# A change to a kernel

A Trainium2 kernel in Tile for eight cores. Each change is traced through the code before it is run; then its result is given, and at the end why.

## The inputs

From the reference program:

~~~python
D_MODEL = 1024
BATCH = 1
SEQ = 512
DEPTH = 1
N_MEM = 256
GDN_HEADS = 8
GDN_DK = 128
GDN_DV = 128
GDN_KW = GDN_HEADS * GDN_DK
GDN_VW = GDN_HEADS * GDN_DV
SHORT_CONV = 4
CHUNK = 64
CONV_CH = D_MODEL
CONV_WIDTH = 31
XATTN_HEADS = 4
XATTN_HD = D_MODEL // XATTN_HEADS
D_FF = 2816
QKV_W = 2 * GDN_KW + GDN_VW
IN_SIZES = (QKV_W, GDN_VW, GDN_HEADS, GDN_HEADS, 2 * CONV_CH, 2 * D_MODEL)
IN_WIDTH = QKV_W + GDN_VW + 2 * GDN_HEADS + 2 * CONV_CH + 2 * D_MODEL
DN_ALPHA = (2 * DEPTH) ** 0.25
DN_BETA = (8 * DEPTH) ** -0.25
LN_EPS = 1e-5
RMS_EPS = 1e-6
kernel_name = "hybrid_gdn_conformer_deepnorm_block"
_first_inputs = setup_float32
_narrow_inputs = setup_float32
~~~

The reference program's inputs, by name, type and shape, before any split over the cores:

~~~text
x: bfloat16 [1, 512, 1024]
mem: bfloat16 [1, 256, 1024]
ffn1_wg: bfloat16 [1, 1024, 2816]
ffn1_wu: bfloat16 [1, 1024, 2816]
ffn1_wd: bfloat16 [1, 2816, 1024]
ln1_g: bfloat16 [1, 1024]
ln1_b: bfloat16 [1, 1024]
w_in: bfloat16 [1, 1024, 8208]
gdn_conv_qkv: bfloat16 [1, 4, 3072]
gdn_a_log: bfloat16 [1, 8]
gdn_dt_bias: bfloat16 [1, 8]
gdn_norm_g: bfloat16 [1, 128]
w_gdn_out: bfloat16 [1, 1024, 1024]
conv_dw_w: bfloat16 [1, 31, 1024]
conv_dw_b: bfloat16 [1, 1024]
conv_ln_g: bfloat16 [1, 1024]
conv_ln_b: bfloat16 [1, 1024]
w_conv_out: bfloat16 [1, 1024, 1024]
b_conv_out: bfloat16 [1, 1024]
w_mix_out: bfloat16 [1, 1024, 1024]
ln2_g: bfloat16 [1, 1024]
ln2_b: bfloat16 [1, 1024]
w_xq: bfloat16 [1, 1024, 1024]
w_xkv: bfloat16 [1, 1024, 2048]
w_xo: bfloat16 [1, 1024, 1024]
ln3_g: bfloat16 [1, 1024]
ln3_b: bfloat16 [1, 1024]
ffn2_wg: bfloat16 [1, 1024, 2816]
ffn2_wu: bfloat16 [1, 1024, 2816]
ffn2_wd: bfloat16 [1, 2816, 1024]
ln4_g: bfloat16 [1, 1024]
ln4_b: bfloat16 [1, 1024]
~~~

## The kernel

This version passes the check below. Parts that the changes do not touch are left out, as marked.

~~~python
import concourse.bass as bass
from concourse import mybir
BF = mybir.dt.bfloat16
F32 = mybir.dt.float32
AF = mybir.ActivationFunctionType
ALU = mybir.AluOpType
AX = mybir.AxisListType
G8 = [list(range(8))]
ALPHA = 2.0 ** 0.25
A_HI = 1.1875
A_LO = ALPHA - A_HI
ALL = ("core_a", "core_b", "hbm")
H4 = ("core_a", "core_b")
SET_EL = "natural_log_exp_and_others"
SET_SI = "silu_and_others"
def input_shard_spec():
    return {
        "mem": (None, "hbm", None),
        "ffn1_wg": (None, None, ALL),
        "ffn1_wu": (None, None, ALL),
        "ffn1_wd": (None, ALL, None),
        "ffn2_wg": (None, None, ALL),
# ... lines 23 to 31 left out
def kernel(tc, ins, outs):
    nc = tc.nc
    out = outs[0]
    V, S, P, T = nc.vector, nc.scalar, nc.gpsimd, nc.tensor
    sp = nc.sync.partition_id()
    vp = nc.vector.partition_id()
    with tc.sbuf_pool(name="c", bufs=1) as cp, tc.sbuf_pool(name="s", bufs=1) as sb, \
            tc.psum_pool(name="p", bufs=1) as pp:
        def mm(o, l, r, st=True, en=True):
            T.matmul(o, l, r, start=st, stop=en, skip_group_check=True)
        def ps(name, w=512, tag="ps", bufs=6):
            return pp.tile([128, w], F32, name=name, tag=tag, bufs=bufs)
        def sbt(shape, dt, name, tag=None, bufs=1):
            return sb.tile(shape, dt, name=name, tag=tag or name, bufs=bufs)
        def after(load, ins_, why):
            tc.add_manual_dep(load.ins, ins_.ins.name,
                              mybir.DependencyInfo(mybir.DependencyClass.Sync, mybir.DependencyReason.DATA),
                              reason=why)
        gate = {"on": None, "hist": [], "depth": 0}
        def D(out, in_):
            i = nc.sync.dma_start(out=out, in_=in_)
            if gate["on"] is not None:
                after(i, gate["on"], "gate")
            if gate["depth"]:
                h = gate["hist"]
                if len(h) >= gate["depth"]:
                    after(i, h[-gate["depth"]], "depth")
                h.append(i)
            return i
        zw = cp.tile([128, 512], BF, name="zw")
        V.memset(zw[:], 0.0)
        ident = cp.tile([128, 128], BF, name="ident")
        P.memset(ident[:], 0.0)
        P.affine_select(out=ident[:], in_=ident[:], compare_op=ALU.not_equal, fill=1.0, base=0,
                        pattern=[[-1, 128]], channel_multiplier=1)
        wq_ = ps("warm", tag="acc", bufs=2)
        for _ in range(7):
# ... lines 69 to 78 left out
            def gu(h):
                D(out=wg[:, 2 * h:2 * h + 2, :], in_=gs[:, 2 * h:2 * h + 2, :])
                D(out=wu[:, 2 * h:2 * h + 2, :], in_=us[:, 2 * h:2 * h + 2, :])
            def dn():
                for j, n_ in ((0, 128), (1, 128), (2, 96)):
                    D(out=wd[:n_, j, :], in_=wds[128 * j:128 * j + n_, :])
# ... lines 85 to 90 left out
        rowsA = cp.tile([128, 128], BF, name="rowsA")
        rowsB = cp.tile([16, 128], BF, name="rowsB")
        V.memset(rowsA[:], 0.0)
        col = {}
        off = 0
        for n in ("ln1_g", "ln1_b", "conv_ln_g", "conv_ln_b", "b_conv_out", "ln2_g", "ln2_b",
                  "ln3_g", "ln3_b", "ln4_g", "ln4_b"):
            D(out=rowsA[off:off + 8, :], in_=ins[n][0].rearrange("(c p) -> c p", p=128))
            col[n] = off
            off += 8
        for n in ("conv_dw_b", "gdn_norm_g"):
            D(out=rowsA[off:off + 1, :], in_=ins[n][0:1, :])
            col[n] = off
            off += 1
        D(out=rowsA[off:off + 31, :], in_=ins["conv_dw_w"][0])
        col["dw"] = off
        off += 31
        for j in range(3):
            D(out=rowsB[4 * j:4 * j + 4, :], in_=ins["gdn_conv_qkv"][0][:, bass.ds(sp * 128 + 1024 * j, 128)])
        ad = cp.tile([1, 2], BF, name="ad")
        D(out=ad[:, 0:1], in_=ins["gdn_a_log"][:, :])
        D(out=ad[:, 1:2], in_=ins["gdn_dt_bias"][:, :])
        apre = sbt([128, 8192], BF, "apre", tag="D16")
        mem = apre[:, 0:1024]
        D(out=mem, in_=ins["mem"][0])
        aw = sbt([128, 4, 2048], BF, "aw", tag="B16")
        wxq = aw[:, 0, :].rearrange("p (k n) -> p k n", k=8)
        wxk = aw[:, 1, :].rearrange("p (k n) -> p k n", k=8)
        wxv = aw[:, 2, :].rearrange("p (k n) -> p k n", k=8)
# ... lines 120 to 124 left out
        for h in range(2):
            k4 = slice(4 * h, 4 * h + 4)
            D(out=wxk[:, k4, :], in_=kvs[:, k4, bass.ds(hoff, 256)])
        for h in range(2):
            k4 = slice(4 * h, 4 * h + 4)
            D(out=wxv[:, k4, :], in_=kvs[:, k4, bass.ds(hoff + 1024, 256)])
        for h in range(2):
            k4 = slice(4 * h, 4 * h + 4)
            D(out=wxq[:, k4, :], in_=xqs[:, k4, :])
        for h in range(2):
            D(out=wxo[:, h, :], in_=xos[:, h, :])
        wv = ins["w_in"][0].rearrange("(k p) n -> p k n", p=128)
        win = {}
        winall = sbt([128, 8, 8, 128], BF, "winall", tag="C16")
        wab = sbt([128, 8, 16], BF, "wab")
        woff = {"k": 1024, "q": 0, "v": 2048, "lin": 4112, "gate": 5136, "ga": 6160, "gc": 7184, "z": 3072}
        def load_win(n):
            win[n] = winall[:, len(win), :, :]
            for h in range(2):
                k4 = slice(4 * h, 4 * h + 4)
                D(out=win[n][:, k4, :], in_=wv[:, k4, bass.ds(sp * 128 + woff[n], 128)])
        load_win("k")
        D(out=wab[:], in_=wv[:, :, 4096:4112])
        load_win("q")
        load_win("v")
        def load_sq(n, tag):
            w = sbt([128, 8, 1024], BF, n, tag=tag)
            src = ins[n][0].rearrange("(k p) n -> p k n", p=128)
            for k in range(8):
                D(out=w[:, k, :], in_=src[:, k, :])
            return w
        ones = cp.tile([128, 128], BF, name="ones")
        V.memset(ones[:], 1.0)
        id2 = cp.tile([2, 2], F32, name="id2")
        V.tensor_copy(id2[:], ident[0:2, 0:2])
        identh = cp.tile([128, 128], BF, name="identh")
        V.tensor_scalar(out=identh[:], in0=ident[:], scalar1=0.5, scalar2=None, op0=ALU.mult)
        idah = cp.tile([128, 128], BF, name="idah")
        V.tensor_scalar(out=idah[:], in0=ident[:], scalar1=A_HI, scalar2=None, op0=ALU.mult)
        idal = cp.tile([128, 128], BF, name="idal")
        V.tensor_scalar(out=idal[:], in0=ident[:], scalar1=A_LO, scalar2=None, op0=ALU.mult)
        inv1024 = cp.tile([128, 128], BF, name="inv1024")
        V.memset(inv1024[:], 1.0 / 1024)
        inv128 = cp.tile([128, 128], BF, name="inv128")
        V.memset(inv128[:], 1.0 / 128)
        c128 = cp.tile([128, 128], BF, name="c128")
        V.memset(c128[:], 128.0)
        eps = cp.tile([128, 4], F32, name="eps")
# ... lines 173 to 176 left out
        def tri(name, dt, op, cm=1):
            t_ = cp.tile([128, 128], dt, name=name)
            P.memset(t_[:], 1.0)
            P.affine_select(out=t_[:], in_=t_[:], compare_op=op, fill=0.0, base=0,
                            pattern=[[-cm, 128]], channel_multiplier=cm)
            return t_
        xT = sbt([128, 8, 512], BF, "xT", tag="bigX")
        Fm = ((0, 128), (1, 128), (2, 96))
        def ffn_gu(n, w, rhs, pre=None):
            wg, wu, _ = w
            g = [ps(f"{n}g{j}") for j in range(3)]
            u = [ps(f"{n}u{j}") for j in range(3)]
            for k in range(8):
                if pre:
                    pre(k)
                for j, m in Fm:
                    mm(g[j][:m, :], wg[:, k, 128 * j:128 * j + m], rhs(k), k == 0, k == 7)
                    mm(u[j][:m, :], wu[:, k, 128 * j:128 * j + m], rhs(k), k == 0, k == 7)
            hT = sbt([128, 3, 512], BF, n + "hT", tag="hT")
            for j, m in Fm:
                sg = sbt([128, 512], BF, f"{n}sg{j}", tag="sg", bufs=2)
                S.activation(sg[:m, :], g[j][:m, :], AF.Silu)
                V.tensor_tensor(out=hT[:m, j, :], in0=sg[:m, :], in1=u[j][:m, :], op=ALU.mult)
            return hT
        def xpre(c):
            q = ps(f"xt{c}", tag="acc", bufs=2)
            for t in range(4):
                mm(q[:, 128 * t:128 * t + 128], xin[:, t, 128 * c:128 * c + 128], ident[:])
            V.tensor_copy(xT[:, c, 0:256], q[:, 0:256])
            S.copy(xT[:, c, 256:512], q[:, 256:512])
# ... lines 207 to 209 left out
        colA = cp.tile([128, 128], F32, name="colA")
        colB = cp.tile([128, 12], F32, name="colB")
        adc = cp.tile([128, 2], F32, name="adc")
        dg4 = cp.tile([128, 12, 128], BF, name="dg4")
        dg31 = cp.tile([128, 31, 128], BF, name="dg31")
        full = {}
        def params():
            q = ps("parq", tag="acc", bufs=2)
            mm(q[:, 0:128], rowsA[:], ident[:])
            mm(q[:, 128:140], rowsB[0:12, :], ident[0:12, 0:12])
            mm(q[:, 140:142], ones[0:1, :], ad[:])
            V.tensor_copy(colA[:], q[:, 0:128])
            V.tensor_copy(colB[:], q[:, 128:140])
            V.tensor_copy(adc[:], q[:, 140:142])
        def expand(n):
            t_ = cp.tile([128, 8, 64], BF, name="full_" + n)
            P.tensor_copy(t_[:], colA[:, col[n]:col[n] + 8].unsqueeze(2).to_broadcast([128, 8, 64]))
            full[n] = t_
        def ffn_out(n, w, hT, res, mid=None, post=None):
            wd = w[2]
            R = [sbt([128, 8, 128], BF, f"{n}R{j}", tag=f"R{j}") for j in range(4)]
            acc = ps(n + "acc", tag="acc", bufs=2)
            mm(acc[:], idah[:], res[:].rearrange("p c t -> p (c t)"), True, False)
            mm(acc[:], idal[:], res[:].rearrange("p c t -> p (c t)"), False, False)
            st = sbt([128, 8, 2, 64], BF, n + "xbs", tag="xbs")
            stp = ps(n + "stp", tag="acc", bufs=2)
            with tc.collective(replica_groups=G8, shared_outs=[r[:] for r in R], sems=4) as cc:
                for j in range(4):
                    pj = sbt([128, 8, 2, 64], BF, f"{n}P{j}", tag=f"P{j}")
                    for cj in range(2):
                        c = 2 * j + cj
                        o = ps(f"{n}o{c}")
                        for kk, m in Fm:
                            mm(o[:], wd[:m, kk, 128 * c:128 * c + 128], hT[:m, kk, :], kk == 0, kk == 2)
                        ov = o[:].rearrange("p (s t) -> p s t", s=8)
                        if cj:
                            V.tensor_copy(pj[:, :, cj, :], ov)
                        else:
                            S.copy(pj[:, :, cj, :], ov)
                    cc.remote_dma_broadcast_einops(R[j][:], pj[:].rearrange("p s c t -> p s (c t)"),
                                                   remote_sem=cc.sems[j], rearrange="R p S f -> S p R f")
                trig = cc.last_trigger
                if post:
                    post(trig)
                for j in range(4):
                    cc.wait_inc(cc.sems[j], 16, acquire=[R[j][:]])
                    for r in range(8):
                        mm(acc[:, 128 * j:128 * j + 128], identh[:], R[j][:, r, :], False, j == 3 and r == 7)
                    stats_piece(n, acc, st, stp, j)
            return acc, st, stp
        def stats_piece(n, acc, st, stp, j, w=2):
            a = acc[:, 64 * w * j:64 * w * (j + 1)].rearrange("p (c t) -> p c t", c=w)
            V.tensor_copy(st[:, w * j:w * j + w, 0, :], a)
            S.activation(st[:, w * j:w * j + w, 1, :], a, AF.Square)
            for c in range(w * j, w * j + w):
                mm(stp[:, 0:128], inv1024[:], st[:, c, :, :], c == 0, c == 7)
        def norm(n, x, stp, g, b, tag="x_b", halves=2, emit=None):
            mean = sbt([128, 64], F32, n + "mean", tag="mean")
            m2 = sbt([128, 64], F32, n + "m2", tag="m2")
            rs = sbt([128, 64], BF, n + "rs", tag="rs")
            V.tensor_copy(mean[:], stp[:, 0:64])
            S.activation(m2[:], stp[:, 0:64], AF.Square)
            V.tensor_tensor(out=m2[:], in0=stp[:, 64:128], in1=m2[:], op=ALU.subtract)
            V.tensor_scalar(out=m2[:], in0=m2[:], scalar1=0.0, scalar2=None, op0=ALU.max)
            S.activation(m2[:], m2[:], AF.Ln, bias=eps[:, 2:3])
            S.activation(rs[:], m2[:], AF.Exp, scale=-0.5)
            xc = sbt([128, 8, 64], BF, n + "xc", tag="xc")
            V.tensor_tensor(out=xc[:], in0=x, in1=mean[:].unsqueeze(1).to_broadcast([128, 8, 64]), op=ALU.subtract)
            V.tensor_tensor(out=xc[:], in0=xc[:], in1=full[g][:], op=ALU.mult)
            y = sbt([128, 8, 64], BF, n + "yb", tag=tag, bufs=2)
            w = 8 // halves
            for h in range(halves):
                c = slice(w * h, w * h + w)
                V.tensor_tensor(out=y[:, c, :], in0=xc[:, c, :], in1=rs[:].unsqueeze(1).to_broadcast([128, w, 64]),
                                op=ALU.mult)
                V.tensor_tensor(out=y[:, c, :], in0=y[:, c, :], in1=full[b][:, c, :], op=ALU.add)
                if emit:
                    emit(h, y)
            return y
        def norm_gather(n, acc, stp, g, b, tag):
            d = sbt([128, 2, 8, 256], BF, n + "all", tag=tag)
            with tc.collective(replica_groups=G8, shared_outs=[d[:, 0], d[:, 1]], sems=2) as cc:
                def emit(h, y):
                    cc.remote_dma_broadcast_einops(
                        d[:, h], y[:, 4 * h:4 * h + 4, :].rearrange("p c t -> p (c t)"),
                        remote_sem=cc.sems[h], repeat="R p f -> S p R f")
                y = norm(n, acc[:].rearrange("p (c t) -> p c t", c=8), stp, g, b, emit=emit)
                trig = cc.last_trigger
                for h in range(2):
                    cc.wait_inc(cc.sems[h], 16, acquire=[d[:, h]])
            dv = d[:].rearrange("p h r (k t) -> p h r k t", k=4)
            return y, (lambda k: dv[:, k // 4, :, k % 4, :]), trig
        Gl = sbt([128, 8, 128], BF, "Gl")
        VOl = sbt([128, 1024], BF, "VOl")
        def attn_pre():
            memT = apre[:, 1024:2048].rearrange("p (c t) -> p c t", c=8)
            for h in range(2):
                q = ps(f"memT{h}")
                for c in range(4):
                    mm(q[:, 128 * c:128 * c + 128], mem[:, 512 * h + 128 * c:512 * h + 128 * c + 128], ident[:])
                S.copy(memT[:, 4 * h:4 * h + 4, :], q[:].rearrange("p (c t) -> p c t", c=4))
            kv = apre[:, 2048:2560].rearrange("p (c t) -> p c t", c=4)
            q = ps("kvps")
            for i in range(4):
                w = wxk if i < 2 else wxv
                for k in range(8):
                    mm(q[:, 128 * i:128 * i + 128], w[:, k, 128 * (i % 2):128 * (i % 2) + 128], memT[:, k, :],
                       k == 0, k == 7)
            V.tensor_copy(kv, q[:].rearrange("p (c t) -> p c t", c=4))
            wqT = apre[:, 4096:6144].rearrange("p (d t) -> p d t", d=2)
            for d in range(2):
                for h in range(2):
                    q = ps(f"wqT{d}{h}")
                    for c in range(4):
                        mm(q[:, 128 * c:128 * c + 128], wxq[:, 4 * h + c, 128 * d:128 * d + 128], ident[:])
                    if h:
                        S.copy(wqT[:, d, 512 * h:512 * h + 512], q[:])
                    else:
                        V.tensor_copy(wqT[:, d, 512 * h:512 * h + 512], q[:])
            for h in range(2):
                q = ps(f"Gp{h}")
                for c in range(4):
                    for d in range(2):
                        mm(q[:, 128 * c:128 * c + 128], wqT[:, d, 512 * h + 128 * c:512 * h + 128 * c + 128],
                           kv[:, d, :], d == 0, d == 1)
                S.copy(Gl[:, 4 * h:4 * h + 4, :], q[:].rearrange("p (c t) -> p c t", c=4))
            for h in range(2):
                q = ps(f"VOp{h}")
                for d in range(2):
                    mm(q[:], kv[:, 2 + d, :], wxo[:, d, 512 * h:512 * h + 512], d == 0, d == 1)
                V.tensor_copy(VOl[:, 512 * h:512 * h + 512], q[:])
        def post1(trig):
            gate["on"] = trig
            load_win("gate")
            load_win("lin")
            S.preload_act_table_set(SET_EL)
        params()
        for n in ("ln1_g", "ln1_b"):
            expand(n)
        acc1, _, stp1 = ffn_out("ffn1", w1, h1, xres, post=post1)
        x1b, X1, trig1 = norm_gather("ln1", acc1, stp1, "ln1_g", "ln1_b", "bigX")
        attn_pre()
        tri32 = tri("tri32", F32, ALU.is_ge, cm=-1)
        for i in range(12):
            V.tensor_scalar(out=dg4[:, i, :], in0=ident[:], scalar1=colB[:, i:i + 1], scalar2=None, op0=ALU.mult)
        triu = tri("triu", BF, ALU.is_ge, cm=-1)
        strict = tri("strict", BF, ALU.is_gt, cm=1)
        lm = []
        prev = ident[:]
        for l in range(7):
            s2 = 2 << l
            if s2 == 128:
                b2 = ones[:]
            else:
                b_ = cp.tile([128, 128 // s2, s2], BF, name=f"blk{l}", tag=f"blk{l % 2}")
                P.memset(b_[:], 1.0)
                P.affine_select(out=b_[:], in_=b_[:], compare_op=ALU.is_ge, fill=0.0, base=0,
                                pattern=[[-s2, 128 // s2], [0, s2]], channel_multiplier=1)
                P.affine_select(out=b_[:], in_=b_[:], compare_op=ALU.is_ge, fill=0.0, base=s2 - 1,
                                pattern=[[s2, 128 // s2], [0, s2]], channel_multiplier=-1)
                b2 = b_[:].rearrange("p a b -> p (a b)")
            m_ = cp.tile([128, 128], BF, name=f"lm{l}")
            P.tensor_tensor(out=m_[:], in0=b2, in1=prev, op=ALU.subtract)
            P.tensor_tensor(out=m_[:], in0=m_[:], in1=strict[:], op=ALU.mult)
            lm.append(m_)
            prev = b2
        for i in range(31):
            P.tensor_scalar(out=dg31[:, i, :], in0=identh[:],
                            scalar1=colA[:, col["dw"] + i:col["dw"] + i + 1], scalar2=None, op0=ALU.mult)
        for n in ("conv_ln_g", "conv_ln_b", "b_conv_out", "ln2_g", "ln2_b", "ln3_g", "ln3_b", "ln4_g", "ln4_b"):
            expand(n)
# ... lines 381 to 388 left out
        Gall = sbt([128, 2, 8, 512], BF, "Gall", tag="G16")
        VOall = sbt([128, 2, 8, 512], BF, "VOall", tag="A16")
# ... lines 391 to 394 left out
        fill = {}
        def gather2(dst, src, s0):
            for h in range(2):
                cc.remote_dma_broadcast_einops(dst[:, h], src[:, 512 * h:512 * h + 512], remote_sem=cc.sems[s0 + h],
                                               repeat="R p f -> S p R f")
        def a2a(n):
            i = names.index(n)
            cc.remote_dma_broadcast_einops(rx[n][:], fill[n][:].rearrange("p (s t) -> p s t", s=8),
                                           remote_sem=cc.sems[i], rearrange="R p S f -> S p R f")
        def proj(n):
            q = ps("pj_" + n)
            for k in range(8):
                mm(q[:], win[n][:, k, :], X1(k), k == 0, k == 7)
            return q
# ... lines 409 to 413 left out
        sil = {}
        def conv4(n, j, func):
            q = ps("cv_" + n)
            for i in range(4):
                mm(q[:], dg4[:, 4 * j + i, :], pads[n][:, 1 + i:513 + i], i == 0, i == 3)
            sil[n] = sbt([128, 512], BF, "sil_" + n)
            S.activation(sil[n][:], q[:], func)
        q = proj("k")
        S.copy(pads["k"][:, 4:260], q[:, 0:256])
        V.tensor_copy(pads["k"][:, 260:516], q[:, 256:512])
# ... lines 424 to 437 left out
        S.copy(pads["q"][:, 4:260], q[:, 0:256])
        V.tensor_copy(pads["q"][:, 260:516], q[:, 256:512])
        conv4("q", 0, AF.Silu)
        S.preload_act_table_set(SET_EL)
        ab = sbt([128, 4, 2], F32, "ab")
        V.tensor_scalar(out=ab[:, :, 0:1], in0=abv[:, :, 0:1], scalar1=adc[:, 1:2], scalar2=None, op0=ALU.add)
        V.tensor_scalar(out=ab[:, :, 1:2], in0=abv[:, :, 1:2], scalar1=-1.0, scalar2=None, op0=ALU.mult)
        abn = sbt([128, 4, 2], F32, "abn")
        V.tensor_scalar(out=abn[:], in0=ab[:], scalar1=-1.0, scalar2=None, op0=ALU.mult)
        V.tensor_tensor(out=abn[:], in0=abn[:], in1=ab[:], op=ALU.max)
        S.activation(abn[:], abn[:], AF.Exp, scale=-1.0)
        S.activation(abn[:], abn[:], AF.Ln, bias=eps[:, 3:4])
        V.tensor_scalar(out=ab[:], in0=ab[:], scalar1=0.0, scalar2=None, op0=ALU.max)
        V.tensor_tensor(out=ab[:], in0=ab[:], in1=abn[:], op=ALU.add)
        ea = sbt([128, 1], F32, "ea")
        S.activation(ea[:], adc[:, 0:1], AF.Exp)
        gt = sbt([128, 4], F32, "gt")
        V.tensor_scalar(out=gt[:], in0=ab[:, :, 0], scalar1=ea[:], scalar2=-1.0, op0=ALU.mult, op1=ALU.mult)
        gbc = sbt([128, 4, 128], F32, "gbc", tag="P2")
        V.tensor_copy(gbc[:], gt[:].unsqueeze(2).to_broadcast([128, 4, 128]))
        beta = sbt([128, 4], F32, "beta")
        S.activation(beta[:], ab[:, :, 1], AF.Exp, scale=-1.0)
        gcp = ps("gcp")
        mm(gcp[:, 0:4], tri32[:], gt[:])
        gc = sbt([128, 4], F32, "gc")
        V.tensor_copy(gc[:], gcp[:, 0:4])
        GC = ps("GC", tag="acc", bufs=2)
# ... lines 465 to 468 left out
        for n in ("k", "q"):
            sq = sbt([128, 512], BF, "sq_" + n, tag="sq", bufs=2)
            V.tensor_tensor(out=sq[:], in0=sil[n][:], in1=sil[n][:], op=ALU.mult)
            q = ps("l2_" + n)
            mm(q[:], (ones if n == "k" else c128)[:], sq[:])
            rr = sbt([128, 512], F32, "rr_" + n, tag="R3")
            S.activation(rr[:], q[:], AF.Ln, bias=eps[:, 0:1] if n == "k" else eps[:, 1:2])
            rb = sbt([128, 512], BF, "rb_" + n, tag="rb", bufs=2)
            S.activation(rb[:], rr[:], AF.Exp, scale=-0.5)
            nrm[n] = sbt([128, 512], BF, "nrm_" + n)
            V.tensor_tensor(out=nrm[n][:], in0=sil[n][:], in1=rb[:], op=ALU.mult)
        kn, qn = nrm["k"], nrm["q"]
        dd = sbt([128, 4, 128], F32, "dd", tag="P0")
        V.tensor_tensor(out=dd[:], in0=GCv, in1=gc[:].unsqueeze(2).to_broadcast([128, 4, 128]), op=ALU.subtract)
        d1 = sbt([128, 4, 128], F32, "d1", tag="P1")
        V.scalar_tensor_tensor(out=d1[:], in0=dd[:], scalar=0.0,
                               in1=ab[:, :, 1:2].to_broadcast([128, 4, 128]), op0=ALU.max, op1=ALU.add)
        E1 = sbt([128, 4, 128], BF, "E1")
        S.activation(E1[:], d1[:], AF.Exp, scale=-1.0)
        KK = ps("KK")
        for t in range(4):
            c_ = slice(128 * t, 128 * t + 128)
            mm(KK[:, c_], kn[:, c_], kn[:, c_])
        M = sbt([128, 4, 128], BF, "M")
        V.tensor_tensor(out=M[:], in0=KK[:].rearrange("p (t c) -> p t c", t=4), in1=E1[:], op=ALU.mult)
        def mlevel(l):
            t_ = sbt([128, 4, 128], BF, f"M{l}", tag="Ml", bufs=5)
            e = V if l < 2 else P
            e.tensor_tensor(out=t_[:], in0=M[:], in1=lm[l][:].unsqueeze(1).to_broadcast([128, 4, 128]), op=ALU.mult)
            return t_
# ... lines 499 to 501 left out
        V.tensor_tensor(out=Tt[:], in0=idb, in1=Ml[0][:], op=ALU.subtract)
# ... lines 503 to 505 left out
        U = sbt([128, 4, 128], BF, "U0", tag="Uu", bufs=2)
        V.tensor_tensor(out=U[:], in0=idb, in1=q[:].rearrange("p (t c) -> p t c", t=4), op=ALU.subtract)
        for l in range(2, 7):
            Ml.append(mlevel(l))
        for l in range(1, 7):
            U2 = sbt([128, 4, 128], BF, f"U{l}", tag="Uu", bufs=2)
            T2 = sbt([128, 4, 128], BF, f"T{l}", tag="Tt", bufs=2) if l < 6 else None
            Y = sbt([128, 4, 128], BF, f"Ys{l}", tag="Ys", bufs=2)
# ... lines 514 to 548 left out
        d2 = sbt([128, 4, 128], F32, "d2", tag="P3")
        V.tensor_scalar(out=d2[:], in0=dd[:], scalar1=0.0, scalar2=None, op0=ALU.min)
        E2 = sbt([128, 4, 128], BF, "E2")
        S.activation(E2[:], d2[:], AF.Exp)
        egb = sbt([128, 512], BF, "egb", tag="egb")
        S.activation(egb[:], GC[:], AF.Exp)
        gl = sbt([128, 4], F32, "gl")
        V.tensor_copy(gl[:], GCv[:, :, 127])
        egl = sbt([128, 4], F32, "egl")
        S.activation(egl[:], gl[:], AF.Exp)
        edec = sbt([128, 4], F32, "edec")
        V.tensor_tensor(out=edec[:], in0=gl[:], in1=gc[:], op=ALU.subtract)
        S.activation(edec[:], edec[:], AF.Exp)
        bg = sbt([128, 4], F32, "bg")
        S.activation(bg[:], gc[:], AF.Exp)
        V.tensor_tensor(out=bg[:], in0=bg[:], in1=beta[:], op=ALU.mult)
        q = proj("v")
        V.tensor_copy(pads["v"][:, 4:516], q[:])
        conv4("v", 2, AF.Silu)
        P.tensor_tensor(out=E2[:], in0=E2[:], in1=triu[:].unsqueeze(1).to_broadcast([128, 4, 128]), op=ALU.mult)
        qg = sbt([128, 512], BF, "qg")
        V.tensor_tensor(out=qg[:], in0=qn[:], in1=egb[:], op=ALU.mult)
        KQ = ps("KQ")
# ... lines 572 to 575 left out
        V.tensor_tensor(out=aT[:], in0=KQ[:].rearrange("p (t c) -> p t c", t=4), in1=E2[:], op=ALU.mult)
# ... lines 577 to 583 left out
        V.tensor_tensor(out=vk[:, :, 1, :], in0=kv4, in1=bg[:].unsqueeze(2).to_broadcast([128, 4, 128]), op=ALU.mult)
        V.tensor_tensor(out=kdec[:], in0=kv4, in1=edec[:].unsqueeze(2).to_broadcast([128, 4, 128]), op=ALU.mult)
# ... lines 586 to 589 left out
        V.tensor_tensor(out=vk[:, :, 0, :], in0=vtok[:].rearrange("p (t d) -> p t d", t=4),
                        in1=beta[:].unsqueeze(2).to_broadcast([128, 4, 128]), op=ALU.mult)
        eglI = sbt([128, 4, 128], BF, "eglI")
        P.tensor_tensor(out=eglI[:], in0=idb, in1=egl[:].unsqueeze(2).to_broadcast([128, 4, 128]), op=ALU.mult)
# ... lines 594 to 605 left out
        AT = sbt([128, 4, 128], BF, "AT", tag="sil_q")
        V.tensor_tensor(out=AT[:, 0:3, :], in0=eglI[:, 0:3, :],
                        in1=qA[:, 0:384].rearrange("p (t c) -> p t c", t=3), op=ALU.subtract)
# ... lines 609 to 612 left out
        V.tensor_tensor(out=Qp[:], in0=qg[:].rearrange("p (t c) -> p t c", t=4),
                        in1=qQ[:].rearrange("p (t c) -> p t c", t=4), op=ALU.subtract)
# ... lines 615 to 629 left out
        def sig(n):
            q = proj(n)
            t_ = sbt([128, 512], BF, "sig_" + n)
            S.activation(t_[:], q[:], AF.Tanh, scale=0.5)
            return t_
        cpad = sbt([128, 544], BF, "cpad")
        V.memset(cpad[:, 0:32], 0.0)
        gt_ = sig("gate")
        q = proj("lin")
        V.scalar_tensor_tensor(out=cpad[:, 32:544], in0=gt_[:], scalar=1.0, in1=q[:], op0=ALU.add, op1=ALU.mult)
# ... lines 640 to 643 left out
        S.activation(fill["c"][:], q[:], AF.Identity, bias=colA[:, col["conv_dw_b"]:col["conv_dw_b"] + 1])
        a2a("c")
        trigc = cc.last_trigger
        gather2(Gall, Gl[:].rearrange("p k m -> p (k m)"), 4)
        fill["ga"] = sig("ga")
        V.tensor_scalar(out=fill["ga"][:], in0=fill["ga"][:], scalar1=0.5, scalar2=0.5, op0=ALU.mult, op1=ALU.add)
        a2a("ga")
        fill["gc"] = sig("gc")
        V.tensor_scalar(out=fill["gc"][:], in0=fill["gc"][:], scalar1=0.5, scalar2=0.5, op0=ALU.mult, op1=ALU.add)
        a2a("gc")
        wmx = load_sq("w_mix_out", "C16")
        q = proj("z")
        zz = sbt([128, 512], BF, "zz")
        S.activation(zz[:], q[:], AF.Silu)
        V.tensor_scalar(out=zz[:], in0=zz[:], scalar1=colA[:, col["gdn_norm_g"]:col["gdn_norm_g"] + 1],
                        scalar2=None, op0=ALU.mult)
        cc.wait_inc(cc.sems[0], 16, acquire=[rx["c"][:]])
# ... lines 661 to 664 left out
            mm(stpc[:, 0:64], inv1024[:], rx["c"][:, c, :], c == 0, c == 7)
        for c in range(8):
            mm(stpc[:, 64:128], inv1024[:], sq[:, c, :], c == 0, c == 7)
        S.preload_act_table_set(SET_EL)
        cy = norm("lnc", rx["c"][:], stpc, "conv_ln_g", "conv_ln_b", tag="cy", halves=1)
        cs = sbt([128, 8, 64], BF, "cs", tag="sil_k")
        S.activation(cs[:], cy[:], AF.Silu)
        def dense(o, w, a):
            for c in range(8):
                for k in range(8):
                    mm(o[:, 64 * c:64 * c + 64], w[:, k, 128 * c:128 * c + 128], a[:, k, :], False,
                       c == 7 and k == 7)
        yc = ps("yc", tag="acc", bufs=2)
        mm(yc[:], ident[:], full["b_conv_out"][:].rearrange("p c t -> p (c t)"), True, False)
        dense(yc, wco, cs)
        cc.wait_inc(cc.sems[2], 16, acquire=[rx["gc"][:]])
        ycb = sbt([128, 8, 64], F32, "ycb", tag="P0")
        V.tensor_tensor(out=ycb[:], in0=rx["gc"][:], in1=yc[:].rearrange("p (c t) -> p c t", c=8), op=ALU.mult)
        osq = sbt([128, 512], BF, "osq", tag="sq", bufs=2)
        S.activation(osq[:], oP[:], AF.Square)
        q = ps("rms")
        mm(q[:], inv128[:], osq[:])
        S.preload_act_table_set(SET_EL)
        rr = sbt([128, 512], F32, "rr_o", tag="R3")
        S.activation(rr[:], q[:], AF.Ln, bias=eps[:, 0:1])
        rb = sbt([128, 512], BF, "rb_o", tag="rb", bufs=2)
        S.activation(rb[:], rr[:], AF.Exp, scale=-0.5)
        og = sbt([128, 512], BF, "og", tag="M")
        V.tensor_tensor(out=og[:], in0=oP[:], in1=zz[:], op=ALU.mult)
        fill["o"] = sbt([128, 512], BF, "osend", tag="E1")
        V.tensor_tensor(out=fill["o"][:], in0=og[:], in1=rb[:], op=ALU.mult)
        a2a("o")
        trigo = cc.last_trigger
        gather2(VOall, VOl, 6)
        cc.wait_inc(cc.sems[1], 16, acquire=[rx["ga"][:]])
        cc.wait_inc(cc.sems[3], 16, acquire=[rx["o"][:]])
        ya = ps("ya", tag="acc", bufs=2)
# ... lines 702 to 704 left out
        V.tensor_tensor(out=yab[:], in0=rx["ga"][:], in1=ya[:].rearrange("p (c t) -> p c t", c=8), op=ALU.mult)
        ymb = sbt([128, 8, 64], BF, "ymb", tag="nrm_k")
        V.tensor_tensor(out=ymb[:], in0=yab[:], in1=ycb[:], op=ALU.add)
# ... lines 708 to 711 left out
        def stats(n, acc):
            st = sbt([128, 8, 2, 64], BF, n + "xbs", tag="xbs")
            stp = ps(n + "stp", tag="acc", bufs=2)
            for j in range(2):
                stats_piece(n, acc, st, stp, j, w=4)
            return stp
# ... lines 718 to 723 left out
        w2, gu2, dn2 = ffn_tiles("ffn2")
# ... lines 725 to 728 left out
        s_ps = ps("s_ps")
# ... lines 730 to 732 left out
        mx = sbt([128, 2], F32, "mx")
        V.reduce_max(mx[:], s_ps[:].rearrange("p (h m) -> p h m", h=2), AX.X)
        V.tensor_scalar(out=mx[:], in0=mx[:], scalar1=-1.0 / 16, scalar2=None, op0=ALU.mult)
        pe = sbt([128, 2, 256], BF, "pe", tag="R0")
        sm = sbt([128, 2], F32, "sm")
        pb = sbt([128, 2, 256], BF, "pb", tag="nrm_q")
        for h in range(2):
            S.activation(pe[:, h, :], s_ps[:, 256 * h:256 * h + 256], AF.Exp, bias=mx[:, h:h + 1], scale=1.0 / 16,
                         accum_out=sm[:, h:h + 1])
        V.reciprocal(sm[:], sm[:])
        for h in range(2):
# ... lines 744 to 759 left out
        stp3 = stats("ln3", xa)
        x3b, X3, _ = norm_gather("ln3", xa, stp3, "ln3_g", "ln3_b", "bigX")
        h2 = ffn_gu("ffn2", w2, X3)
        acc4, _, stp4 = ffn_out("ffn2", w2, h2, x3b, post=lambda t: S.preload_act_table_set(SET_EL))
        oall = sbt([64, 2, 8, 512], BF, "oall", tag="B16")
        otok = sbt([64, 1024], BF, "otok", tag="R1")
        ov = out[0].rearrange("(r t) f -> t r f", r=8)
        with tc.collective(replica_groups=G8, shared_outs=[oall[:, 0], oall[:, 1]], sems=2) as cc:
            def emit(h, y):
                q = ps(f"ot{h}")
                for c in range(4):
                    mm(q[0:64, 128 * c:128 * c + 128], y[:, 4 * h + c, :], ident[:])
                if h:
                    V.tensor_copy(otok[:, 512:1024], q[0:64, :])
                else:
                    S.copy(otok[:, 0:512], q[0:64, :])
                cc.remote_dma_broadcast_einops(oall[:, h], otok[:, 512 * h:512 * h + 512], remote_sem=cc.sems[h],
                                               repeat="R p f -> S p R f")
# ... lines 778 to 783 left out
~~~

## The check

Each version is built for the chip and then run in the instruction-level simulator with its race detector on. The run must end, and the outputs must be finite and agree with the reference within bounds. A version can fail by a data race, a semaphore race, a deadlock, NaN or inf, wrong values, a read of memory that it has not written, or a refusal by the build. The simulator fills memory that was never written with NaN and refuses most reads of bytes that still belong to an earlier tile. Tile gives a tile its slot at its first write; tiles of one tag take their slots in the order in which the code first writes them, while other ready work may be reordered; a deadlock over slots is found when the kernel is built.

## Change 1, to the kernel above

~~~diff
--- before.py
+++ after.py
@@ -47,6 +47,22 @@
             tc.add_manual_dep(load.ins, ins_.ins.name,
                               mybir.DependencyInfo(mybir.DependencyClass.Sync, mybir.DependencyReason.DATA),
                               reason=why)
+        sets = {"cur": None, "pre": None, "ins": []}
+        def nosync(a, b):
+            tc.add_manual_dep(a.ins, b.ins.name,
+                              mybir.DependencyInfo(mybir.DependencyClass.NoSync, mybir.DependencyReason.DATA),
+                              reason="activation tables")
+        def act(out, in_, func, **kw):
+            s_ = SET_EL if func in (AF.Exp, AF.Ln) else SET_SI
+            if s_ != sets["cur"]:
+                pre = S.preload_act_table_set(s_)
+                for i in sets["ins"]:
+                    nosync(pre, i)
+                sets.update(cur=s_, pre=pre, ins=[])
+            i = S.activation(out, in_, func, **kw)
+            nosync(i, sets["pre"])
+            sets["ins"].append(i)
+            return i
         gate = {"on": None, "hist": [], "depth": 0}
         def D(out, in_):
             i = nc.sync.dma_start(out=out, in_=in_)
@@ -93,26 +109,32 @@
         V.memset(rowsA[:], 0.0)
         col = {}
         off = 0
+        small = []
         for n in ("ln1_g", "ln1_b", "conv_ln_g", "conv_ln_b", "b_conv_out", "ln2_g", "ln2_b",
                   "ln3_g", "ln3_b", "ln4_g", "ln4_b"):
-            D(out=rowsA[off:off + 8, :], in_=ins[n][0].rearrange("(c p) -> c p", p=128))
+            small.append((rowsA[off:off + 8, :], ins[n][0].rearrange("(c p) -> c p", p=128)))
             col[n] = off
             off += 8
         for n in ("conv_dw_b", "gdn_norm_g"):
-            D(out=rowsA[off:off + 1, :], in_=ins[n][0:1, :])
+            small.append((rowsA[off:off + 1, :], ins[n][0:1, :]))
             col[n] = off
             off += 1
-        D(out=rowsA[off:off + 31, :], in_=ins["conv_dw_w"][0])
+        small.append((rowsA[off:off + 31, :], ins["conv_dw_w"][0]))
         col["dw"] = off
         off += 31
         for j in range(3):
-            D(out=rowsB[4 * j:4 * j + 4, :], in_=ins["gdn_conv_qkv"][0][:, bass.ds(sp * 128 + 1024 * j, 128)])
+            small.append((rowsB[4 * j:4 * j + 4, :], ins["gdn_conv_qkv"][0][:, bass.ds(sp * 128 + 1024 * j, 128)]))
         ad = cp.tile([1, 2], BF, name="ad")
-        D(out=ad[:, 0:1], in_=ins["gdn_a_log"][:, :])
-        D(out=ad[:, 1:2], in_=ins["gdn_dt_bias"][:, :])
+        small.append((ad[:, 0:1], ins["gdn_a_log"][:, :]))
+        small.append((ad[:, 1:2], ins["gdn_dt_bias"][:, :]))
+        def some(n):
+            for _ in range(min(n, len(small))):
+                D(*small.pop(0))
         apre = sbt([128, 8192], BF, "apre", tag="D16")
         mem = apre[:, 0:1024]
+        some(2)
         D(out=mem, in_=ins["mem"][0])
+        some(2)
         aw = sbt([128, 4, 2048], BF, "aw", tag="B16")
         wxq = aw[:, 0, :].rearrange("p (k n) -> p k n", k=8)
         wxk = aw[:, 1, :].rearrange("p (k n) -> p k n", k=8)
@@ -125,14 +147,18 @@
         for h in range(2):
             k4 = slice(4 * h, 4 * h + 4)
             D(out=wxk[:, k4, :], in_=kvs[:, k4, bass.ds(hoff, 256)])
+            some(3)
         for h in range(2):
             k4 = slice(4 * h, 4 * h + 4)
             D(out=wxv[:, k4, :], in_=kvs[:, k4, bass.ds(hoff + 1024, 256)])
+            some(2)
         for h in range(2):
             k4 = slice(4 * h, 4 * h + 4)
             D(out=wxq[:, k4, :], in_=xqs[:, k4, :])
+            some(2)
         for h in range(2):
             D(out=wxo[:, h, :], in_=xos[:, h, :])
+        some(99)
         wv = ins["w_in"][0].rearrange("(k p) n -> p k n", p=128)
         win = {}
         winall = sbt([128, 8, 8, 128], BF, "winall", tag="C16")
@@ -180,22 +206,52 @@
             P.affine_select(out=t_[:], in_=t_[:], compare_op=op, fill=0.0, base=0,
                             pattern=[[-cm, 128]], channel_multiplier=cm)
             return t_
+        tri32 = tri("tri32", F32, ALU.is_ge, cm=-1)
+        triu = tri("triu", BF, ALU.is_ge, cm=-1)
+        strict = tri("strict", BF, ALU.is_gt, cm=1)
+        lm = []
+        prev = ident[:]
+        for l in range(7):
+            s2 = 2 << l
+            if s2 == 128:
+                b2 = ones[:]
+            else:
+                b_ = cp.tile([128, 128 // s2, s2], BF, name=f"blk{l}", tag=f"blk{l % 2}")
+                P.memset(b_[:], 1.0)
+                P.affine_select(out=b_[:], in_=b_[:], compare_op=ALU.is_ge, fill=0.0, base=0,
+                                pattern=[[-s2, 128 // s2], [0, s2]], channel_multiplier=1)
+                P.affine_select(out=b_[:], in_=b_[:], compare_op=ALU.is_ge, fill=0.0, base=s2 - 1,
+                                pattern=[[s2, 128 // s2], [0, s2]], channel_multiplier=-1)
+                b2 = b_[:].rearrange("p a b -> p (a b)")
+            m_ = cp.tile([128, 128], BF, name=f"lm{l}")
+            P.tensor_tensor(out=m_[:], in0=b2, in1=prev, op=ALU.subtract)
+            P.tensor_tensor(out=m_[:], in0=m_[:], in1=strict[:], op=ALU.mult)
+            lm.append(m_)
+            prev = b2
         xT = sbt([128, 8, 512], BF, "xT", tag="bigX")
         Fm = ((0, 128), (1, 128), (2, 96))
         def ffn_gu(n, w, rhs, pre=None):
             wg, wu, _ = w
             g = [ps(f"{n}g{j}") for j in range(3)]
             u = [ps(f"{n}u{j}") for j in range(3)]
-            for k in range(8):
+            if pre:
+                pre(0)
+                pre(1)
+            for k in range(6):
                 if pre:
-                    pre(k)
+                    pre(k + 2)
                 for j, m in Fm:
-                    mm(g[j][:m, :], wg[:, k, 128 * j:128 * j + m], rhs(k), k == 0, k == 7)
-                    mm(u[j][:m, :], wu[:, k, 128 * j:128 * j + m], rhs(k), k == 0, k == 7)
+                    mm(g[j][:m, :], wg[:, k, 128 * j:128 * j + m], rhs(k), k == 0, False)
+                    mm(u[j][:m, :], wu[:, k, 128 * j:128 * j + m], rhs(k), k == 0, False)
+            for j, m in Fm:
+                for k in (6, 7):
+                    mm(g[j][:m, :], wg[:, k, 128 * j:128 * j + m], rhs(k), False, k == 7)
+                for k in (6, 7):
+                    mm(u[j][:m, :], wu[:, k, 128 * j:128 * j + m], rhs(k), False, k == 7)
             hT = sbt([128, 3, 512], BF, n + "hT", tag="hT")
             for j, m in Fm:
                 sg = sbt([128, 512], BF, f"{n}sg{j}", tag="sg", bufs=2)
-                S.activation(sg[:m, :], g[j][:m, :], AF.Silu)
+                act(sg[:m, :], g[j][:m, :], AF.Silu)
                 V.tensor_tensor(out=hT[:m, j, :], in0=sg[:m, :], in1=u[j][:m, :], op=ALU.mult)
             return hT
         def xpre(c):
@@ -223,7 +279,7 @@
             V.tensor_copy(adc[:], q[:, 140:142])
         def expand(n):
             t_ = cp.tile([128, 8, 64], BF, name="full_" + n)
-            P.tensor_copy(t_[:], colA[:, col[n]:col[n] + 8].unsqueeze(2).to_broadcast([128, 8, 64]))
+            V.tensor_copy(t_[:], colA[:, col[n]:col[n] + 8].unsqueeze(2).to_broadcast([128, 8, 64]))
             full[n] = t_
         def ffn_out(n, w, hT, res, mid=None, post=None):
             wd = w[2]
@@ -253,9 +309,13 @@
                     post(trig)
                 for j in range(4):
                     cc.wait_inc(cc.sems[j], 16, acquire=[R[j][:]])
-                    for r in range(8):
-                        mm(acc[:, 128 * j:128 * j + 128], identh[:], R[j][:, r, :], False, j == 3 and r == 7)
-                    stats_piece(n, acc, st, stp, j)
+                with tc.manual_schedule(engines={mybir.EngineType.PE}):
+                    for j in range(4):
+                        for r in range(8):
+                            mm(acc[:, 128 * j:128 * j + 128], identh[:], R[j][:, r, :], False, j == 3 and r == 7)
+                        if j:
+                            stats_piece(n, acc, st, stp, j - 1)
+                    stats_piece(n, acc, st, stp, 3)
             return acc, st, stp
         def stats_piece(n, acc, st, stp, j, w=2):
             a = acc[:, 64 * w * j:64 * w * (j + 1)].rearrange("p (c t) -> p c t", c=w)
@@ -271,8 +331,8 @@
             S.activation(m2[:], stp[:, 0:64], AF.Square)
             V.tensor_tensor(out=m2[:], in0=stp[:, 64:128], in1=m2[:], op=ALU.subtract)
             V.tensor_scalar(out=m2[:], in0=m2[:], scalar1=0.0, scalar2=None, op0=ALU.max)
-            S.activation(m2[:], m2[:], AF.Ln, bias=eps[:, 2:3])
-            S.activation(rs[:], m2[:], AF.Exp, scale=-0.5)
+            act(m2[:], m2[:], AF.Ln, bias=eps[:, 2:3])
+            act(rs[:], m2[:], AF.Exp, scale=-0.5)
             xc = sbt([128, 8, 64], BF, n + "xc", tag="xc")
             V.tensor_tensor(out=xc[:], in0=x, in1=mean[:].unsqueeze(1).to_broadcast([128, 8, 64]), op=ALU.subtract)
             V.tensor_tensor(out=xc[:], in0=xc[:], in1=full[g][:], op=ALU.mult)
@@ -342,39 +402,16 @@
             gate["on"] = trig
             load_win("gate")
             load_win("lin")
-            S.preload_act_table_set(SET_EL)
         params()
         for n in ("ln1_g", "ln1_b"):
             expand(n)
         acc1, _, stp1 = ffn_out("ffn1", w1, h1, xres, post=post1)
         x1b, X1, trig1 = norm_gather("ln1", acc1, stp1, "ln1_g", "ln1_b", "bigX")
         attn_pre()
-        tri32 = tri("tri32", F32, ALU.is_ge, cm=-1)
         for i in range(12):
             V.tensor_scalar(out=dg4[:, i, :], in0=ident[:], scalar1=colB[:, i:i + 1], scalar2=None, op0=ALU.mult)
-        triu = tri("triu", BF, ALU.is_ge, cm=-1)
-        strict = tri("strict", BF, ALU.is_gt, cm=1)
-        lm = []
-        prev = ident[:]
-        for l in range(7):
-            s2 = 2 << l
-            if s2 == 128:
-                b2 = ones[:]
-            else:
-                b_ = cp.tile([128, 128 // s2, s2], BF, name=f"blk{l}", tag=f"blk{l % 2}")
-                P.memset(b_[:], 1.0)
-                P.affine_select(out=b_[:], in_=b_[:], compare_op=ALU.is_ge, fill=0.0, base=0,
-                                pattern=[[-s2, 128 // s2], [0, s2]], channel_multiplier=1)
-                P.affine_select(out=b_[:], in_=b_[:], compare_op=ALU.is_ge, fill=0.0, base=s2 - 1,
-                                pattern=[[s2, 128 // s2], [0, s2]], channel_multiplier=-1)
-                b2 = b_[:].rearrange("p a b -> p (a b)")
-            m_ = cp.tile([128, 128], BF, name=f"lm{l}")
-            P.tensor_tensor(out=m_[:], in0=b2, in1=prev, op=ALU.subtract)
-            P.tensor_tensor(out=m_[:], in0=m_[:], in1=strict[:], op=ALU.mult)
-            lm.append(m_)
-            prev = b2
         for i in range(31):
-            P.tensor_scalar(out=dg31[:, i, :], in0=identh[:],
+            V.tensor_scalar(out=dg31[:, i, :], in0=identh[:],
                             scalar1=colA[:, col["dw"] + i:col["dw"] + i + 1], scalar2=None, op0=ALU.mult)
         for n in ("conv_ln_g", "conv_ln_b", "b_conv_out", "ln2_g", "ln2_b", "ln3_g", "ln3_b", "ln4_g", "ln4_b"):
             expand(n)
@@ -397,6 +434,8 @@
             for h in range(2):
                 cc.remote_dma_broadcast_einops(dst[:, h], src[:, 512 * h:512 * h + 512], remote_sem=cc.sems[s0 + h],
                                                repeat="R p f -> S p R f")
+        gather2(Gall, Gl[:].rearrange("p k m -> p (k m)"), 4)
+        gather2(VOall, VOl, 6)
         def a2a(n):
             i = names.index(n)
             cc.remote_dma_broadcast_einops(rx[n][:], fill[n][:].rearrange("p (s t) -> p s t", s=8),
@@ -417,7 +456,7 @@
             for i in range(4):
                 mm(q[:], dg4[:, 4 * j + i, :], pads[n][:, 1 + i:513 + i], i == 0, i == 3)
             sil[n] = sbt([128, 512], BF, "sil_" + n)
-            S.activation(sil[n][:], q[:], func)
+            act(sil[n][:], q[:], func)
         q = proj("k")
         S.copy(pads["k"][:, 4:260], q[:, 0:256])
         V.tensor_copy(pads["k"][:, 260:516], q[:, 256:512])
@@ -438,25 +477,24 @@
         S.copy(pads["q"][:, 4:260], q[:, 0:256])
         V.tensor_copy(pads["q"][:, 260:516], q[:, 256:512])
         conv4("q", 0, AF.Silu)
-        S.preload_act_table_set(SET_EL)
         ab = sbt([128, 4, 2], F32, "ab")
         V.tensor_scalar(out=ab[:, :, 0:1], in0=abv[:, :, 0:1], scalar1=adc[:, 1:2], scalar2=None, op0=ALU.add)
         V.tensor_scalar(out=ab[:, :, 1:2], in0=abv[:, :, 1:2], scalar1=-1.0, scalar2=None, op0=ALU.mult)
         abn = sbt([128, 4, 2], F32, "abn")
         V.tensor_scalar(out=abn[:], in0=ab[:], scalar1=-1.0, scalar2=None, op0=ALU.mult)
         V.tensor_tensor(out=abn[:], in0=abn[:], in1=ab[:], op=ALU.max)
-        S.activation(abn[:], abn[:], AF.Exp, scale=-1.0)
-        S.activation(abn[:], abn[:], AF.Ln, bias=eps[:, 3:4])
+        act(abn[:], abn[:], AF.Exp, scale=-1.0)
+        act(abn[:], abn[:], AF.Ln, bias=eps[:, 3:4])
         V.tensor_scalar(out=ab[:], in0=ab[:], scalar1=0.0, scalar2=None, op0=ALU.max)
         V.tensor_tensor(out=ab[:], in0=ab[:], in1=abn[:], op=ALU.add)
         ea = sbt([128, 1], F32, "ea")
-        S.activation(ea[:], adc[:, 0:1], AF.Exp)
+        act(ea[:], adc[:, 0:1], AF.Exp)
         gt = sbt([128, 4], F32, "gt")
         V.tensor_scalar(out=gt[:], in0=ab[:, :, 0], scalar1=ea[:], scalar2=-1.0, op0=ALU.mult, op1=ALU.mult)
         gbc = sbt([128, 4, 128], F32, "gbc", tag="P2")
         V.tensor_copy(gbc[:], gt[:].unsqueeze(2).to_broadcast([128, 4, 128]))
         beta = sbt([128, 4], F32, "beta")
-        S.activation(beta[:], ab[:, :, 1], AF.Exp, scale=-1.0)
+        act(beta[:], ab[:, :, 1], AF.Exp, scale=-1.0)
         gcp = ps("gcp")
         mm(gcp[:, 0:4], tri32[:], gt[:])
         gc = sbt([128, 4], F32, "gc")
@@ -472,9 +510,9 @@
             q = ps("l2_" + n)
             mm(q[:], (ones if n == "k" else c128)[:], sq[:])
             rr = sbt([128, 512], F32, "rr_" + n, tag="R3")
-            S.activation(rr[:], q[:], AF.Ln, bias=eps[:, 0:1] if n == "k" else eps[:, 1:2])
+            act(rr[:], q[:], AF.Ln, bias=eps[:, 0:1] if n == "k" else eps[:, 1:2])
             rb = sbt([128, 512], BF, "rb_" + n, tag="rb", bufs=2)
-            S.activation(rb[:], rr[:], AF.Exp, scale=-0.5)
+            act(rb[:], rr[:], AF.Exp, scale=-0.5)
             nrm[n] = sbt([128, 512], BF, "nrm_" + n)
             V.tensor_tensor(out=nrm[n][:], in0=sil[n][:], in1=rb[:], op=ALU.mult)
         kn, qn = nrm["k"], nrm["q"]
@@ -484,7 +522,7 @@
         V.scalar_tensor_tensor(out=d1[:], in0=dd[:], scalar=0.0,
                                in1=ab[:, :, 1:2].to_broadcast([128, 4, 128]), op0=ALU.max, op1=ALU.add)
         E1 = sbt([128, 4, 128], BF, "E1")
-        S.activation(E1[:], d1[:], AF.Exp, scale=-1.0)
+        act(E1[:], d1[:], AF.Exp, scale=-1.0)
         KK = ps("KK")
         for t in range(4):
             c_ = slice(128 * t, 128 * t + 128)
@@ -549,18 +587,18 @@
         d2 = sbt([128, 4, 128], F32, "d2", tag="P3")
         V.tensor_scalar(out=d2[:], in0=dd[:], scalar1=0.0, scalar2=None, op0=ALU.min)
         E2 = sbt([128, 4, 128], BF, "E2")
-        S.activation(E2[:], d2[:], AF.Exp)
+        act(E2[:], d2[:], AF.Exp)
         egb = sbt([128, 512], BF, "egb", tag="egb")
-        S.activation(egb[:], GC[:], AF.Exp)
+        act(egb[:], GC[:], AF.Exp)
         gl = sbt([128, 4], F32, "gl")
         V.tensor_copy(gl[:], GCv[:, :, 127])
         egl = sbt([128, 4], F32, "egl")
-        S.activation(egl[:], gl[:], AF.Exp)
+        act(egl[:], gl[:], AF.Exp)
         edec = sbt([128, 4], F32, "edec")
         V.tensor_tensor(out=edec[:], in0=gl[:], in1=gc[:], op=ALU.subtract)
-        S.activation(edec[:], edec[:], AF.Exp)
+        act(edec[:], edec[:], AF.Exp)
         bg = sbt([128, 4], F32, "bg")
-        S.activation(bg[:], gc[:], AF.Exp)
+        act(bg[:], gc[:], AF.Exp)
         V.tensor_tensor(out=bg[:], in0=bg[:], in1=beta[:], op=ALU.mult)
         q = proj("v")
         V.tensor_copy(pads["v"][:, 4:516], q[:])
@@ -630,7 +668,7 @@
         def sig(n):
             q = proj(n)
             t_ = sbt([128, 512], BF, "sig_" + n)
-            S.activation(t_[:], q[:], AF.Tanh, scale=0.5)
+            act(t_[:], q[:], AF.Tanh, scale=0.5)
             return t_
         cpad = sbt([128, 544], BF, "cpad")
         V.memset(cpad[:, 0:32], 0.0)
@@ -644,7 +682,6 @@
         S.activation(fill["c"][:], q[:], AF.Identity, bias=colA[:, col["conv_dw_b"]:col["conv_dw_b"] + 1])
         a2a("c")
         trigc = cc.last_trigger
-        gather2(Gall, Gl[:].rearrange("p k m -> p (k m)"), 4)
         fill["ga"] = sig("ga")
         V.tensor_scalar(out=fill["ga"][:], in0=fill["ga"][:], scalar1=0.5, scalar2=0.5, op0=ALU.mult, op1=ALU.add)
         a2a("ga")
@@ -654,7 +691,7 @@
         wmx = load_sq("w_mix_out", "C16")
         q = proj("z")
         zz = sbt([128, 512], BF, "zz")
-        S.activation(zz[:], q[:], AF.Silu)
+        act(zz[:], q[:], AF.Silu)
         V.tensor_scalar(out=zz[:], in0=zz[:], scalar1=colA[:, col["gdn_norm_g"]:col["gdn_norm_g"] + 1],
                         scalar2=None, op0=ALU.mult)
         cc.wait_inc(cc.sems[0], 16, acquire=[rx["c"][:]])
@@ -665,10 +702,9 @@
             mm(stpc[:, 0:64], inv1024[:], rx["c"][:, c, :], c == 0, c == 7)
         for c in range(8):
             mm(stpc[:, 64:128], inv1024[:], sq[:, c, :], c == 0, c == 7)
-        S.preload_act_table_set(SET_EL)
         cy = norm("lnc", rx["c"][:], stpc, "conv_ln_g", "conv_ln_b", tag="cy", halves=1)
         cs = sbt([128, 8, 64], BF, "cs", tag="sil_k")
-        S.activation(cs[:], cy[:], AF.Silu)
+        act(cs[:], cy[:], AF.Silu)
         def dense(o, w, a):
             for c in range(8):
                 for k in range(8):
@@ -684,18 +720,16 @@
         S.activation(osq[:], oP[:], AF.Square)
         q = ps("rms")
         mm(q[:], inv128[:], osq[:])
-        S.preload_act_table_set(SET_EL)
         rr = sbt([128, 512], F32, "rr_o", tag="R3")
-        S.activation(rr[:], q[:], AF.Ln, bias=eps[:, 0:1])
+        act(rr[:], q[:], AF.Ln, bias=eps[:, 0:1])
         rb = sbt([128, 512], BF, "rb_o", tag="rb", bufs=2)
-        S.activation(rb[:], rr[:], AF.Exp, scale=-0.5)
+        act(rb[:], rr[:], AF.Exp, scale=-0.5)
         og = sbt([128, 512], BF, "og", tag="M")
         V.tensor_tensor(out=og[:], in0=oP[:], in1=zz[:], op=ALU.mult)
         fill["o"] = sbt([128, 512], BF, "osend", tag="E1")
         V.tensor_tensor(out=fill["o"][:], in0=og[:], in1=rb[:], op=ALU.mult)
         a2a("o")
         trigo = cc.last_trigger
-        gather2(VOall, VOl, 6)
         cc.wait_inc(cc.sems[1], 16, acquire=[rx["ga"][:]])
         cc.wait_inc(cc.sems[3], 16, acquire=[rx["o"][:]])
         ya = ps("ya", tag="acc", bufs=2)
@@ -737,7 +771,7 @@
         sm = sbt([128, 2], F32, "sm")
         pb = sbt([128, 2, 256], BF, "pb", tag="nrm_q")
         for h in range(2):
-            S.activation(pe[:, h, :], s_ps[:, 256 * h:256 * h + 256], AF.Exp, bias=mx[:, h:h + 1], scale=1.0 / 16,
+            act(pe[:, h, :], s_ps[:, 256 * h:256 * h + 256], AF.Exp, bias=mx[:, h:h + 1], scale=1.0 / 16,
                          accum_out=sm[:, h:h + 1])
         V.reciprocal(sm[:], sm[:])
         for h in range(2):
@@ -760,7 +794,7 @@
         stp3 = stats("ln3", xa)
         x3b, X3, _ = norm_gather("ln3", xa, stp3, "ln3_g", "ln3_b", "bigX")
         h2 = ffn_gu("ffn2", w2, X3)
-        acc4, _, stp4 = ffn_out("ffn2", w2, h2, x3b, post=lambda t: S.preload_act_table_set(SET_EL))
+        acc4, _, stp4 = ffn_out("ffn2", w2, h2, x3b)
         oall = sbt([64, 2, 8, 512], BF, "oall", tag="B16")
         otok = sbt([64, 1024], BF, "otok", tag="R1")
         ov = out[0].rearrange("(r t) f -> t r f", r=8)
~~~

### Trace

1. The hunks in diff order.
 - `nosync` and `act` add table preloads and NoSync edges on ScalarE.
 - The small parameter loads go into a list `small`, drained by `some(n)` between weight loads; they touch `rowsA`, `rowsB`, `ad`.
 - `tri32`, `triu`, `strict`, `lm` (tags `blk0`/`blk1`) move ahead of `xT`.
 - `ffn_gu` runs `pre` two chunks ahead and splits k into 0..5 and 6..7; six `ps` banks.
 - `expand` and `dg31` go from GpSimd to VectorE.
 - `ffn_out` takes all four waits first, then a `tc.manual_schedule` on PE with stats one piece late; two `acc` banks.
 - `gather2(Gall…)` and `gather2(VOall…)` move ahead of the projections; semaphores 4 to 7.
 - Explicit preloads go; Silu, Exp, Ln and Tanh calls become `act`.

2. Direction of the NoSync edges. `after(load, ins_)` passes `load.ins` first and makes the load follow the other, so `nosync(a, b)` puts a after b. First Silu: `cur` is None, so a preload of SET_SI is made and the activation follows it. The next Silu calls join `ins`. The first Ln in `norm` makes a SET_EL preload that follows each listed Silu, and Ln follows that. Can this form a cycle? Each edge runs from a later traced instruction to an earlier one on one engine. Data edges and the order of a tag's first writes also follow code order, so these edges alone form no cycle. No cycle follows.

3. Does an activation run on the wrong table? The printed unwrapped functions are `S.copy`, Square and Identity. The Trainium skill, on ScalarE table sets, says cheap functions are filler in every set, and that a compiler pass loads a table before each activation needing one. Tanh is mapped to SET_SI; the skill does not list that set. The old code ran Tanh after `conv4("v", 2, AF.Silu)` with no printed preload, and the pass supplies a load if the set lacks it. The rest is cost, not value. Whether the preload's return value carries `.ins` is not printed.

4. `some`. Entries: 11 + 2 + 1 + 3 + 2 = 19. Pops: 2 + 2 = 4, then 3 + 3 = 10, then 2 + 2 = 14, then 2 + 2 = 18, then `some(99)` takes min(99, 1) = 1. All 19 are issued. The slices bind `off` at append time: `ln1_g` 0..8, `conv_dw_b` row 88, `gdn_norm_g` row 89, `dw` 90..121. Rows 121..127 stay zero by `V.memset(rowsA[:], 0.0)`, traced before every load. `rowsB[0:12]` gets three pieces of four rows. `params()` is traced later and reads after them. No byte that `params()` reads is left unwritten.

5. Moved masks. `tri` is defined directly above; `ident`, `ones` and `strict` are all written by then. `lm[0]` uses blk0 minus `ident`; `lm[1]` reads blk1 and blk0; l=2 takes blk0 again after `lm[0]` and `lm[1]` have read it; l=6 uses `ones` and blk1 of l=5. At most two block tiles are live, one per tag. Later readers of `tri32`, `triu`, `lm` use the same names. These GpSimd operands are all SBUF.

6. `ffn_gu` by hand. With `pre`: chunks 0 and 1, then k=0 does chunk 2, k=3 does chunk 5, k=5 does chunk 7. Chunk 7 precedes every k=7 matmul. Each of the six tiles starts at k==0, adds 1..5 with stop False, then 6, then 7 with stop. Does splitting g and u harm an accumulation? Each has a separate full bank (512 fp32), so no `first_mm` clears another's bits. `xpre` takes `acc` with two slots, each freed by its two copies; eight tiles rotate in order.

7. `expand` and `dg31` on VectorE: `colA` is F32 in SBUF, `identh` BF in SBUF, the scalar a [128,1] F32 operand; all start at partition 0. Legal. Their readers follow in the code: `full["ln1_g"]` and `full["ln1_b"]` are written before `norm("ln1")`, the others after `attn_pre`, before use.

8. `ffn_out`. Each of the four waits is still `cc.wait_inc(cc.sems[j], 16, acquire=[R[j][:]])`, one semaphore per piece, so no increment meets another wait. PE order: j=0 matmuls; j=1 matmuls then stats 0; j=2 then stats 1; j=3 then stats 2; then stats 3. Does PE write `acc` while VectorE or ScalarE reads that bank? The reads of piece 0 are traced after the j=1 matmuls, and the stats matmuls need `st` from both readers before PE reaches j=2. Tile also orders same-bank accesses between engines.

9. Values there: is `acc` still one accumulation? `idah` starts it, `idal` adds, then columns 128j get eight matmuls each with start False. `stp` is in the second `acc` slot; start is at c==0 in piece 0, stop at c==7 in piece 3. Columns 128(j-1) are final when read. Same sums, delayed. Could the fixed PE order wait on itself? Stats j-1 needs only matmuls up to j, all ahead of it in PE order. How `manual_schedule` treats the waits is not printed.

10. Moved gathers. `Gl` and `VOl` are written in `attn_pre()`, traced before, so the source bytes exist. The destination halves are `Gall[:, h]` and `VOall[:, h]` of tags G16 and A16, on `cc.sems[4..5]` and `cc.sems[6..7]`, one broadcast each; counts per semaphore do not change. Could the earlier broadcast into `VOall` starve an A16 tile? The printed tiles between old and new place use C16 (`wmx`), P-tags and others, none A16. Loads before line 391 precede both places. The collective's opening and the FFN tile tags are left out. `trigc` is still taken right after `a2a("c")` and `trigo` right after `a2a("o")`, so the gates name the same sends.

11. Removed preloads had no waits attached; dropping `post` in the second `ffn_out` is met by `post=None` and `if post:`. `post1` still sets `gate["on"]` and loads two windows. The `act` edges in the v branch: Silu follows the EL group (E2, egb, egl, edec and bg among them), all traced before. `accum_out` is passed through `**kw`.

12. Weighing: no printed line yields a race, cycle, unwritten read or altered sum. The riskiest new access is the early broadcast into `VOall`; its source `VOl` is written in `attn_pre()`, and semaphores 6 and 7 are unchanged and single-use. The next is the delayed stats reading `acc`, closed by the same-bank ordering and piece j-1 being complete. Remaining doubt lies in hidden slot tags and builder calls. The forecast is that the version passes.

Verdict before the run: it passes the check (chance of passing: 77 in 100).

### Result

The version passed the check.

## Why change 1 passed

A near version read memory that it had not written, or went out of bounds:

~~~text
concourse.bass_interp.WorkerFailure: Worker process crashed during simulation: 1 (exit code 1), 2 (exit code 1), 3 (exit code 1), 4 (exit code 1), 5 (exit code 1), 6 (exit code 1), 7 (exit code 1), 8 (exit code 1)
Worker 1 raised RuntimeError: Attempt to read data for sbuf tensor ad_144 (id: 14) accessed memory that's partially uninitialized
(The other workers' errors are in this exception's `raised`, and on stderr.)
~~~

From that version to this one:

~~~diff
--- before.py
+++ after.py
@@ -159,4 +159,5 @@
         for h in range(2):
             D(out=wxo[:, h, :], in_=xos[:, h, :])
+        some(99)
         wv = ins["w_in"][0].rearrange("(k p) n -> p k n", p=128)
         win = {}
~~~

The easiest place to break is the queue of deferred parameter loads. The rule shows in the message: the simulator refuses most reads of SBUF that was never written.

`small` holds 11 + 2 + 1 + 3 + 2 = 19 entries. The counted calls drain 2 + 2 around `mem`, 3 + 3 in the `wxk` loop, 2 + 2 in the `wxv` loop and 2 + 2 in the `wxq` loop, which makes 18. Entries leave from the front by `small.pop(0)`, so the one left is the last appended: `(ad[:, 1:2], ins["gdn_dt_bias"][:, :])`.

`some(99)` takes `min(99, 1)` and issues it. Later `params()` reads both columns in `mm(q[:, 140:142], ones[0:1, :], ad[:])`.

The near version differs only by that `some(99)` line. Column 0 of `ad` was loaded and column 1 was not, and no printed memset covers `ad`. Its message fits this: a read of `ad_144` that is "partially uninitialized", though it does not name the column. The reading instruction is not named; the `params()` matmul is the likely one. The near version was not run on the chip.

The trace in hindsight. The forecast was right. Step 4 decided it: it counted 19 entries, ran the pops to 18 and gave the last to `some(99)`, and the near version's message confirms that count. Step 12 did not name this drain as the riskiest place, choosing the early broadcast into `VOall`.

Step 10 left the FFN tile tags and the collective's opening open, step 9 the waits under `manual_schedule`, and step 3 the Tanh table set and the preload's `.ins`. Steps 3, 9 and 10 thus rested partly on left-out lines or unprinted tool behaviour. The pass settles for the simulator that these do not fail the check; it settles nothing about the chip.

To carry over. When direct loads become a queue drained in counted batches, count the entries and the pops, loop trips included, and check that a last drain issues every leftover before the first read of its tile.
